# A change to a kernel

A Trainium2 kernel in raw Bass. Each change is traced through the code before it is run; then its result is given, and at the end why.

## The inputs

From the reference program:

~~~python
D_MODEL = 1024
BATCH = 1
SEQ = 512
DEPTH = 1
CHUNK = 64
NORM_EPS = 1e-6
D_FF = 2816
RWKV_HEADS = 16
RWKV_HEAD_DIM = 64
D_RWKV = RWKV_HEADS * RWKV_HEAD_DIM
DECAY_LORA = 64
AAA_LORA = 64
GATE_LORA = 128
GN_EPS = RWKV_HEAD_DIM * 1e-5
ATT_HEADS = 16
ATT_HEAD_DIM = 64
D_ATT = ATT_HEADS * ATT_HEAD_DIM
IDX_HEADS = 8
IDX_HEAD_DIM = 64
INDEX_TOPK = 256
Q_BLOCK = 128
RWKV_COLS = (D_RWKV, D_RWKV, D_RWKV, DECAY_LORA, AAA_LORA, GATE_LORA)
DSA_COLS = (D_ATT, D_ATT, D_ATT, IDX_HEADS * IDX_HEAD_DIM, IDX_HEAD_DIM, IDX_HEADS)
GATE_COLS = (D_MODEL, D_MODEL)
D_SHIFT = sum(RWKV_COLS)
D_IN = sum(RWKV_COLS) + sum(DSA_COLS) + sum(GATE_COLS)
kernel_name = "hybrid_rwkv7_dsa_macaron_block"
_drawn_inputs = setup_inputs
def setup_inputs(seed: int = 0) -> dict:
    key = jax.random.key(seed)
    keys = jax.random.split(key, 32)
    counter = [0]
    def next_key():
        kk = keys[counter[0]]
        counter[0] += 1
        return kk
    def normal(shape, scale):
        return scale * jax.random.normal(next_key(), shape, jnp.float32)
    def gain(shape):
        return 1.0 + normal(shape, 0.05)
    L = DEPTH
    return {
        'x': normal((BATCH, SEQ, D_MODEL), 1.0),
        'ffn1_norm': gain((L, D_MODEL)),
        'ffn1_w_gate': normal((L, D_MODEL, D_FF), D_MODEL ** -0.5),
        'ffn1_w_up': normal((L, D_MODEL, D_FF), D_MODEL ** -0.5),
        'ffn1_w_down': normal((L, D_FF, D_MODEL), D_FF ** -0.5),
        'mix_norm': gain((L, D_MODEL)),
        'w_in': normal((L, D_MODEL, D_IN), D_MODEL ** -0.5),
        'time_mix': jax.random.uniform(next_key(), (L, D_SHIFT), jnp.float32),
        'decay_lora': normal((L, DECAY_LORA, D_RWKV), 0.5 * DECAY_LORA ** -0.5),
        'decay_base': normal((L, D_RWKV), 1.0) - 1.0,
        'aaa_lora': normal((L, AAA_LORA, D_RWKV), 0.5 * AAA_LORA ** -0.5),
        'aaa_base': normal((L, D_RWKV), 0.5),
        'gate_lora': normal((L, GATE_LORA, D_RWKV), GATE_LORA ** -0.5),
        'k_k': 0.85 + normal((L, D_RWKV), 0.05),
        'k_a': gain((L, D_RWKV)),
        'r_k': normal((L, RWKV_HEADS, RWKV_HEAD_DIM), 0.1),
        'gn_weight': gain((L, D_RWKV)),
        'gn_bias': normal((L, D_RWKV), 0.01),
        'w_out_rwkv': normal((L, D_RWKV, D_MODEL), D_RWKV ** -0.5),
        'w_out_attn': normal((L, D_ATT, D_MODEL), D_ATT ** -0.5),
        'w_out': normal((L, D_MODEL, D_MODEL), D_MODEL ** -0.5),
        'ffn2_norm': gain((L, D_MODEL)),
        'ffn2_w_gate': normal((L, D_MODEL, D_FF), D_MODEL ** -0.5),
        'ffn2_w_up': normal((L, D_MODEL, D_FF), D_MODEL ** -0.5),
        'ffn2_w_down': normal((L, D_FF, D_MODEL), D_FF ** -0.5),
        'final_norm': gain((D_MODEL,)),
    }
def setup_inputs(seed=0):
    import zlib
    import numpy as np
    out = dict(_drawn_inputs(seed))
    spreads = {}
    factors = {'decay_lora': 3.526,
     'k_k': 27.494,
     'k_a': 3.677,
     'gn_weight': 4.157,
     'gn_bias': 23.648,
     'ffn2_norm': 2.869}
    for name, (base, spread) in spreads.items():
        noise = np.random.default_rng([zlib.crc32(name.encode()), seed]).standard_normal(out[name].shape)
        drawn = base * np.exp(spread * noise) if base else spread * noise
        out[name] = jnp.asarray(drawn.astype(out[name].dtype))
    for name, factor in factors.items():
        out[name] = (out[name] * factor).astype(out[name].dtype)
    return out
~~~

## The kernel

This version passes the check below. Parts that the changes do not touch are left out, as marked.

~~~python
from contextlib import ExitStack
import numpy as np
import concourse.bass as bass
import concourse.mybir as mybir
F32 = mybir.dt.float32
F32R = mybir.dt.float32r
ALU = mybir.AluOpType
ACT = mybir.ActivationFunctionType
AX = mybir.AxisListType
P = 128
T = 512
D = 1024
KD = D // P
D_FF = 2816
NF = D_FF // P
CH = 64
NCH = T // CH
HEADS = 16
HD = 64
PAIRS = HEADS // 2
# ... lines 21 to 31 left out
PHASES = [("f1", 2 * NF), ("d1", DBLK), ("idx", 8), ("att", 4 * PAIRS), ("ob", KD),
          ("rw", 4 * PAIRS), ("oa", KD), ("out", KD), ("f2", 2 * NF), ("d2", DBLK)]
FIRST, _at, USES, _use = {}, 0, {}, 0
for _n, _c in PHASES:
    FIRST[_n] = _at
    _at += _c
    USES[_n] = _use
# ... lines 39 to 48 left out
class Tally:
    def __init__(self, sem):
        self.sem, self.base, self.n, self.turn, self.per = sem, 0, 0, 0, 0
# ... lines 52 to 55 left out
    def value(self):
        return self.turn * self.per + (self.base + self.n) if self.per else self.base + self.n
    def enter(self, turn, per):
        self.base, self.n, self.turn, self.per = self.base + self.n, 0, turn, per
    def leave(self, turns):
        assert self.n == self.per, (self.n, self.per)
        self.base, self.n, self.turn, self.per = self.base + self.per * turns, 0, 0, 0
def build(nc, x_in, ws, par_in, cst_in, lora_in, glora_in, out, sa_dram, l_dram, pd_dram, t11_dram):
    with ExitStack() as ctx:
# ... lines 65 to 82 left out
        wend = fixed("wend", [P, PAIRS, NCH])
        R0 = (top[0] + 63) // 64 * 64
        K = 1024
# ... lines 86 to 109 left out
        top8 = at("top8", [P, 8], F32, R0 + 62 * K)
# ... lines 111 to 121 left out
        ra = at("ra", [P, PAIRS, T], F32, R0 + 48 * K)
        rb = at("rb", [P, PAIRS, T], F32, R0 + 64 * K)
        rk = at("rk", [P, PAIRS, T], F32, R0 + 80 * K)
        rr = at("rr", [P, PAIRS, T], F32, R0 + 96 * K)
        rv = at("rv", [P, PAIRS, T], F32, R0 + 112 * K)
# ... lines 127 to 152 left out
        rkw = at("rkw", [P, PAIRS, P], F32, Z)
# ... lines 154 to 166 left out
        hi_ready, lo_ready, block_done = sem("hi_ready"), sem("lo_ready"), sem("block_done")
        taken = [sem(f"taken{n}") for n in range(4)]
# ... lines 169 to 173 left out
        silu_ready, prod_ready, act_hi, act_lo = sem("silu_ready"), sem("prod_ready"), sem("act_hi"), sem("act_lo")
# ... lines 175 to 180 left out
        prob_ready, ptr, pt_taken, pv_done, y_hi, y_lo = (sem("prob_ready"), sem("ptr"), sem("pt_taken"),
                                                          sem("pv_done"), sem("y_hi"), sem("y_lo"))
        lora_loaded, lora_mm, lora_ready = sem("lora_loaded"), sem("lora_mm"), sem("lora_ready")
        shifted, kq_ready, kq_sq, kk_ss, kk_norm = (sem("shifted"), sem("kq_ready"), sem("kq_sq"), sem("kk_ss"),
                                                    sem("kk_norm"))
        scanned, decays, prepped, gate_kept, gate_out = (sem("scanned"), sem("decays"), sem("prepped"),
                                                         sem("gate_kept"), sem("gate_out"))
        l_a, l_b, l_mm, l_ready, l_kept = sem("l_a"), sem("l_b"), sem("l_mm"), sem("l_ready"), sem("l_kept")
# ... lines 189 to 191 left out
        c_mat, c_x, c_xs, c_u, c_us = sem("c_mat"), sem("c_x"), sem("c_xs"), sem("c_u"), sem("c_us")
        c_y, c_ys, c_s, c_ss = sem("c_y"), sem("c_ys"), sem("c_s"), sem("c_ss")
        rkw_ready, p_mean, p_sq, p_var, p_sd, p_ss = (sem("rkw_ready"), sem("p_mean"), sem("p_sq"), sem("p_var"),
                                                      sem("p_sd"), sem("p_ss"))
        p_bonus, p_gate, p_y, p_rk, p_diff = sem("p_bonus"), sem("p_gate"), sem("p_y"), sem("p_rk"), sem("p_diff")
        sga_loaded, merged, g_loaded = sem("sga_loaded"), sem("merged"), sem("g_loaded")
        settled = sem("settled")
        out_ready, out_kept = sem("out_ready"), sem("out_kept")
        block = ctx.enter_context(nc.Block())
        def settle(engine):
            engine.sem_inc(settled, 1)
        def halves(buf):
            return [buf[HD * h:HD * h + HD, :, HD * h:HD * h + HD] for h in (0, 1)]
        @block.sync
        def _(sp):
            sp.dma_start(x[:, :, :], x_in.rearrange("k p t -> p k t")).then_inc(x_loaded, 16)
            sp.dma_start(par[:, :], par_in).then_inc(params, 16)
            sp.dma_start(cst[:, :], cst_in).then_inc(params, 16)
# ... lines 210 to 215 stand in the diff
                    sp.dma_start(raw[:, u, :, :], ws[4 * i + u, :, :, :]).then_inc(loaded[u], 16)
            sp.wait_ge(out_ready, KD)
            sp.dma_start(out.rearrange("k p t -> p k t"), outt[:, :, :]).then_inc(out_kept, 16)
            sp.wait_ge(out_kept, 16)
# ... lines 220 to 225 left out
                                            whi[:, u % 2, :, :].bitcast(F32), ALU.subtract).then_inc(lo_ready, 1)
        @block.scalar
        def _(act):
            def split(first, per, i, u):
# ... lines 230 to 236 stand in the diff
                    if src_ready is not None:
                        act.wait_ge(x_done, src_ready + k + 1)
                    nc.scalar.activation(sq[:, k, :], x[:, k, :], ACT.Square).then_inc(n_sq, 1)
                act.wait_ge(n_var, which + 1)
# ... lines 241 to 245 left out
                    nc.scalar.copy(hhi[:, k, :], hn[:, k, :]).then_inc(h_hi, 1)
            def feed(name, j0):
                b0 = FIRST[name]
                with act.Fori(0, NF // 2) as i:
# ... lines 250 to 259 stand in the diff
                b0 = FIRST[name]
                if not last:
                    with act.Fori(0, 2) as i:
                        for u in range(12):
                            split(b0, 12, i, u + 1)
                else:
                    for u in range(2 * 12 - 1):
                        split(b0, 0, 0, u + 1)
            split(0, 0, 0, 0)
            act.wait_ge(x_loaded, 16)
            norm(0, None)
            feed("f1", 0)
            down("d1", False)
            norm(1, 0)
# ... lines 274 to 280 stand in the diff
                    nc.scalar.copy(ik[:, :], bank[0][:, :]).then_inc(taken[0], 1)
                elif u == 5:
                    nc.scalar.mul(iwt[:, :], bank[1][:, :], IW_SCALE).then_inc(taken[1], 1)
                else:
                    nc.scalar.copy(shl[:, u - 6, 1:T + 1], bank[u - 4][:, :]).then_inc(taken[u - 4], 1)
# ... lines 286 to 296 left out
            b0, t0 = FIRST["att"], USES["att"]
            with act.Fori(0, PAIRS // 2) as i:
                for pp in range(2):
# ... lines 300 to 313 stand in the diff
                        for q in range(NQ):
                            w = P * (q + 1)
# ... lines 316 to 331 stand in the diff
            with act.Fori(0, 2) as i:
                for u in range(4):
                    split(b0, 4, i, u + 1)
            for n in range(2 * KD):
# ... lines 336 to 342 stand in the diff
            b0, t0 = FIRST["rw"], USES["rw"]
            with act.Fori(0, PAIRS // 2) as i:
                for pp in range(2):
                    u = 4 * pp
# ... lines 347 to 362 stand in the diff
                    act.wait_ge(kk_ss, 2 * i + pp + 1)
                    nc.scalar.activation(t_sq[:, :], bank[4][:, :], ACT.Sqrt).then_inc(kk_norm, 1)
                    act.wait_ge(scanned, 2 * i + pp + 1)
                    nc.scalar.activation(rb[:, p, :], t_s[:, :], ACT.Exp, scale=DECAY_C).then_inc(decays, 1)
                    nc.scalar.activation(t_sm[:, :], t_sm[:, :], ACT.Exp, scale=-DECAY_C).then_inc(decays, 1)
                    nc.scalar.activation(t_s[:, :], t_s[:, :], ACT.Exp, scale=-DECAY_C).then_inc(decays, 1)
            act.wait_ge(prepped, PAIRS)
            act.wait_ge(zeroed, 2)
# ... lines 371 to 392 stand in the diff
            act.wait_ge(solved, 2)
            act.dma_start(pd_dram, tt[:, :, :, :]).then_inc(p_kept, 16)
            act.dma_start(t11_dram, t11[:, :, :]).then_inc(p_kept, 16)
            act.wait_ge(p_kept, 32)
            act.wait_ge(zeroed, 3)
            with act.Fori(0, NCH) as c:
# ... lines 399 to 405 stand in the diff
                            act.dma_start(pd[o:o + HALF, :, o:o + HALF],
                                          pd_dram[bass.ds(16 * c + 8 * h + g4, 4), k, :, :].rearrange("p s t -> s p t"))\
                                .then_inc(c_loaded, 16)
                        o = HD * h
                        act.dma_start(t11b[o:o + HALF, :, o:o + HALF],
                                      t11_dram[bass.ds(16 * c + 8 * h + g4, 4), :, :].rearrange("p a b -> a p b"))\
# ... lines 412 to 418 stand in the diff
                            nc.scalar.copy(d, src[HD * h:HD * h + HD, g4:g4 + 4, bass.ds(CH * c, CH)])\
                                .then_inc(c_act, 1)
                    act.wait_ge(c_g, it + 1)
# ... lines 422 to 428 stand in the diff
                                       bank[0][HD * h:HD * h + HD, :].rearrange("p (n s) -> p n s", n=4)
                                       [:, :, HD * h:HD * h + HD]).then_inc(c_ys, 1)
            act.wait_ge(c_ss, 2 * NCH)
            act.dma_start(glora[:, :], glora_in).then_inc(g_loaded, 16)
            for p in range(PAIRS):
                act.wait_ge(p_diff, p + 1)
                nc.scalar.activation(g_q[:, :], g_d[:, :], ACT.Square).then_inc(p_sq, 1)
                act.wait_ge(p_var, p + 1)
                nc.scalar.activation(g_r[:, :], g_r[:, :], ACT.Sqrt).then_inc(p_sd, 1)
# ... lines 438 to 444 stand in the diff
                for u in range(4):
                    split(b0, 4, i, u + 1)
                    act.wait_ge(merged, u + 1 + 4 * i)
                    settle(act)
                    nc.scalar.copy(yhi[:, 4 * i + u, :], mtmp[:, u % 2, :]).then_inc(y_hi, 1)
            b0 = FIRST["out"]
# ... lines 451 to 458 left out
        def _(dve):
# ... lines 460 to 485 left out
                        .then_inc(h_lo, 1)
            def feed(name, j0):
                b0 = FIRST[name]
# ... lines 489 to 496 stand in the diff
                        nc.vector.tensor_tensor(alo[:, 2 * i + jj, :], prod[:, :],
                                                ahi[:, 2 * i + jj, :].bitcast(F32), ALU.subtract).then_inc(act_lo, 1)
            def down(name):
# ... lines 500 to 513 stand in the diff
            down("d1")
# ... lines 515 to 521 stand in the diff
            dve.wait_ge(iwt_done, 1)
            nc.vector.tensor_copy(iw[:, :, :], bank[4][:, :].rearrange("p (n s) -> p n s", n=4)).then_inc(iw_ready, 1)
            dve.wait_ge(iw_ready, 1)
# ... lines 525 to 537 left out
            for q in range(1, NQ):
# ... lines 539 to 541 left out
                for _ in range(TOPK // 8):
                    chain(nc.vector.max(top8[:, :], work[:, q - 1, 0:w]))
                    chain(nc.vector.match_replace(work[:, q - 1, 0:w], top8[:, :], work[:, q - 1, 0:w], NEG))
# ... lines 545 to 548 left out
            b0, t0 = FIRST["att"], USES["att"]
            per = 2 * 2 * 5
            with dve.Fori(0, PAIRS // 2) as i:
# ... lines 552 to 564 stand in the diff
                                dve.wait_ge(logit, 3 * head + max(q, 1))
                            src = bank[(4, 4, 5, 6)[q]][:, (P if q == 1 else 0):(P if q == 1 else 0) + w]
                            settle(dve)
# ... lines 568 to 572 left out
                        dve.wait_ge(exped, 4 * head + 4)
# ... lines 574 to 579 left out
                    nc.vector.tensor_tensor(ylo[:, p, :], bank[7][:, :], yhi[:, p, :].bitcast(F32), ALU.subtract)\
                        .then_inc(y_lo, 1)
            step.leave(PAIRS // 2)
# ... lines 583 to 589 stand in the diff
            nc.vector.memset(sh[:, :, 0:1], 0.0).then_inc(zeroed, 1)
            t0 = USES["rw"]
            per = 2 * (3 + 2 + 1 + 2 + 2 + 3)
            with dve.Fori(0, PAIRS // 2) as i:
                step.enter(i, per)
# ... lines 595 to 609 stand in the diff
                    chain(nc.vector.tensor_tensor_scan(t_s[:, :], resets, rb[:, p, :], 0.0, ALU.mult, ALU.add))
                    nc.vector.tensor_tensor(t_sm[:, :], t_s[:, :], rb[:, p, :], ALU.subtract).then_inc(scanned, 1)
                    chain(nc.vector.tensor_scalar(t_d[:, :], rk[:, p, :], -1.0, par[:, bass.ds(PAR["k_a"] + p, 1)],
# ... lines 613 to 619 stand in the diff
                    chain(nc.vector.tensor_tensor(t_sq[:, :], t_kk[:, :], rk[:, p, :], ALU.mult))
                    dve.wait_ge(decays, 6 * i + 3 * pp + 3)
                    chain(nc.vector.tensor_tensor(rk[:, p, :], t_d[:, :], rb[:, p, :], ALU.mult))
                    chain(nc.vector.tensor_tensor(rb[:, p, :], t_sq[:, :], rb[:, p, :], ALU.mult))
                    nc.vector.scalar_tensor_tensor(out=ra[:, p, :], in0=t_kk[:, :], scalar=-1.0, in1=t_sm[:, :],
                                                   op0=ALU.mult, op1=ALU.mult)
                    nc.vector.tensor_tensor(rr[:, p, :], rr[:, p, :], t_s[:, :], ALU.mult)
# ... lines 627 to 644 stand in the diff
            for t in range(1, HALF):
                rows = bass.AP(ls, ls[:, t, 0:1].offset, [list(ls[:, 0, 0:1].ap[0]), [HALF * CH + HALF, 2], [0, t], [1, t]])
                chain(nc.vector.tensor_tensor(tprod[:, :, 0:t, 0:t], rows, tt[:, :, 0:t, 0:t], ALU.mult))
# ... lines 648 to 653 left out
            dve.sem_inc(zeroed, 1)
            def four(b):
                return bank[b][:, :].rearrange("p (n s) -> p n s", n=4)
            with dve.Fori(0, NCH) as c:
                step.enter(c, 2)
# ... lines 659 to 665 stand in the diff
                                .then_inc(c_dve, 1)
                    for n, dst in enumerate((vt, bt, kt)):
                        dve.wait_ge(c_tr, 3 * it + n + 1)
                        nc.vector.tensor_copy(dst[:, :, :], four(n)).then_inc(c_us, 1)
                    for n, (dst, mask) in enumerate(((m_rb, incl), (m_ak, strict), (m_rk, incl))):
                        dve.wait_ge(c_gram, 3 * it + n + 1)
                        nc.vector.tensor_tensor(dst[:, :, :], four(3 + n), mask.unsqueeze(1).to_broadcast([P, 4, P]),
                                                ALU.mult).then_inc(c_us, 1)
                    dve.wait_ge(c_ag, it + 1)
# ... lines 675 to 687 stand in the diff
                dve.wait_ge(p_mean, p + 1)
                nc.vector.scalar_tensor_tensor(out=g_d[:, :], in0=bank[4][:, :], scalar=-1.0 / HD, in1=ra[:, p, :],
                                               op0=ALU.mult, op1=ALU.add).then_inc(p_diff, 1)
# ... lines 691 to 707 left out
            b0 = FIRST["oa"]
            dve.wait_ge(sga_loaded, 16 * KD)
            per = 4
            with dve.Fori(0, 2) as i:
# ... lines 712 to 721 stand in the diff
                    chain(nc.vector.tensor_tensor(ylo[:, m, :], mtmp[:, u % 2, :], yhi[:, m, :].bitcast(F32),
                                                  ALU.subtract))
            step.leave(2)
            dve.sem_inc(y_lo, KD)
            b0 = FIRST["out"]
# ... lines 727 to 733 stand in the diff
            norm(2, "ffn2_norm", 3 * KD)
            feed("f2", NF)
            down("d2")
            norm(3, "final_norm", 0)
        @block.tensor
        def _(pe):
            def products(u, acc, hi, lo, tiles, first, last):
# ... lines 741 to 746 left out
                ins.then_inc(block_done, 1)
            def project(first, per, i, u, hi, lo):
                pe.wait_ge(lo_ready, first + u + 1 + per * i)
# ... lines 750 to 754 left out
                    pe.wait_ge(h_lo, h0 + KD)
            def feed(name, j0):
                b0 = FIRST[name]
# ... lines 758 to 771 stand in the diff
                            products(u, bank[m][:, :], ahi, alo, range(8 * k, min(8 * k + 8, NF)), k == 0, k == 2)
            pe.wait_ge(params, 32)
            norm(0, 0)
            feed("f1", 0)
            down("d1", NF)
# ... lines 777 to 790 stand in the diff
                if n == 0:
                    pe.wait_ge(iw_ready, 1)
                if n >= 4:
                    pe.wait_ge(relu_ready, n - 3)
                nc.tensor.matmul(bank[4 + n % 4][:, 0:P * (q + 1)], iq[o:o + HD, hd // 2, P * q:P * q + P],
                                 ik[o:o + HD, 0:P * (q + 1)], start=True, stop=True).then_inc(sc_done, 1)
            b0, t0 = FIRST["att"], USES["att"]
# ... lines 798 to 817 stand in the diff
                            ins = nc.tensor.matmul(bank[(4, 4, 5, 6)[q]][:, c0:c0 + w], qs[o:o + HD, pp, P * q:P * q + P],
                                                   ks[o:o + HD, pp, 0:w], start=True, stop=True)
                            if q != 0:
                                ins.then_inc(logit, 1)
                        for kt_, (lo_q, bk, c0) in enumerate([(0, 4, 0), (1, 5, 0), (2, 6, 0), (3, 6, 2 * P)]):
                            pe.wait_ge(prob_ready, 4 * head + 4)
                            for q in range(lo_q, NQ):
                                ins = nc.tensor.transpose(bank[bk][:, c0 + P * (q - lo_q):c0 + P * (q - lo_q) + P],
                                                          prob[:, q, P * kt_:P * kt_ + P], ident)
                            if kt_ != 2:
# ... lines 828 to 843 stand in the diff
            for n in range(2 * KD):
                if n >= 4:
                    pe.wait_ge(lora_ready, n - 3)
                m = n // 2
                nc.tensor.matmul(bank[4 + n % 4][:, :], lora[:, n % 2, P * m:P * m + P], lx[:, :],
                                 start=True, stop=True).then_inc(lora_mm, 1)
            b0, t0 = FIRST["rw"], USES["rw"]
            pe.wait_ge(lora_ready, 2 * KD)
# ... lines 852 to 869 stand in the diff
                    ins.then_inc(l_mm, 1)
            def group(b, terms):
                for n in range(4):
                    for k, (lhs, rhs) in enumerate(terms):
# ... lines 874 to 887 stand in the diff
                        ins.then_inc(c_tr, 1)
                    pe.wait_ge(c_act, 4 * it + 4)
                    group(3, [(b_bd, r_bd)]).then_inc(c_gram, 1)
                    group(4, [(k_bd, a_bd)]).then_inc(c_gram, 1)
                    group(5, [(k_bd, r_bd)]).then_inc(c_gram, 1)
                    pe.wait_ge(c_loaded, 128 * it + 128)
                    group(6, [(l21, pd)]).then_inc(c_g, 1)
                    pe.wait_ge(c_gs, it + 1)
# ... lines 896 to 902 stand in the diff
                    group(0, [(state[g], r_bd), (m_u, m_rb), (vt, m_rk)]).then_inc(c_y, 1)
                    group(1, [(bt, m_u), (kt, vt)]).then_inc(c_s, 1)
# ... lines 905 to 911 stand in the diff
                    pe.wait_ge(p_y, p)
                nc.tensor.matmul(bank[4][:, :], headsum, ra[:, p, :], start=True, stop=True).then_inc(p_mean, 1)
                nc.tensor.matmul(bank[7][:, :], glora[:, P * p:P * p + P], xg[:, :], start=True, stop=True)\
# ... lines 915 to 917 left out
                pe.wait_ge(p_sq, p + 1)
                nc.tensor.matmul(bank[5][:, :], headsum, g_q[:, :], start=True, stop=True).then_inc(p_ss, 1)
            b0, t0 = FIRST["oa"], USES["oa"]
# ... lines 921 to 933 stand in the diff
            down("d2", 2 * NF)
            norm(3, 0)
def _tiles(w):
# ... lines 937 to 984 left out
def program():
# ... lines 986 to 991 left out
    scratch = [nc.dram_tensor(n, s, F32, kind="Internal").ap() for n, s in
               (("sa_dram", (KD, P, T)), ("l_dram", (NCH, 2, CH, PAIRS, CH)), ("pd_dram", (P, 2, HALF, HALF)),
# ... lines 994 to 1000 left out
~~~

## The check

Each version is built for the chip and then run in the instruction-level simulator with its race detector on. The run must end, and the outputs must be finite and agree with the reference within bounds. A version can fail by a data race, a semaphore race, a deadlock, NaN or inf, wrong values, a read of memory that it has not written, or a refusal by the build. The simulator fills memory that was never written with NaN and refuses most reads of bytes that still belong to an earlier tile. The race detector takes semaphore waits and drains, with what follows from them, as order. Queue order serves between TensorE's matmuls and transposes, except in the row-tile case below; on another engine it does not order a compute instruction's write after an earlier compute instruction's read, whatever the distance. It also counts as data races, when nothing orders them, two engines on one PSUM bank and 32-partition quadrant, reads included; two matmuls from different row tiles of one tiling mode into one bank and quadrant; and two Pool instructions in which different Q7 cores both read or both write the same 16 partitions, the cores being counted from each operand's start partition. A wait on an engine's compute instruction covers its earlier compute instructions. Most reads of SBUF or PSUM bytes last written under another tensor's name are refused, padding included.

## Change 1, to the kernel above

~~~diff
--- before.py
+++ after.py
@@ -210,6 +210,9 @@
             for u in range(4):
                 sp.dma_start(raw[:, u, :, :], ws[u, :, :, :]).then_inc(loaded[u], 16)
             sp.dma_start(lora[:, :, :], lora_in).then_inc(lora_loaded, 16)
+            for s in (block_done, *taken, act_lo, ptr, pt_taken, pv_done, y_lo, shifted, gate_out, kk_norm,
+                      l_mm, l_ready, l_kept, c_s, c_mat, c_y, c_ys, prod_ready, prod_ready):
+                sp.sem_inc(s, 1)
             with sp.Fori(1, NBLK // 4) as i:
                 for u in range(4):
                     sp.wait_ge(lo_ready, 4 * i + u - 3)
@@ -230,7 +233,7 @@
                 b = first + u
                 act.wait_ge(loaded[b % 4], 16 * (b // 4 + 1) + 4 * per * i)
                 if b >= 2 or per:
-                    act.wait_ge(block_done, b - 1 + per * i)
+                    act.wait_ge(block_done, b + per * i)
                 nc.scalar.copy(whi[:, b % 2, :, :], raw[:, b % 4, :, :]).then_inc(hi_ready, 1)
             def norm(which, src_ready):
                 for k in range(KD):
@@ -250,10 +253,10 @@
                     for jj in range(2):
                         u = 2 * jj
                         split(b0, 4, i, u + 1)
-                        act.wait_ge(block_done, b0 + u + 1 + 4 * i)
+                        act.wait_ge(block_done, 1 + b0 + u + 1 + 4 * i)
                         nc.scalar.activation(silu_g[:, :], bank[u][:, :], ACT.Silu).then_inc(silu_ready, 1)
                         split(b0, 4, i, u + 2)
-                        act.wait_ge(prod_ready, 1 + j0 + jj + 1 + 2 * i)
+                        act.wait_ge(prod_ready, 2 + j0 + jj + 1 + 2 * i)
                         settle(act)
                         nc.scalar.copy(ahi[:, 2 * i + jj, :], prod[:, :]).then_inc(act_hi, 1)
             def down(name, last):
@@ -274,7 +277,7 @@
             b0 = FIRST["idx"]
             for u in range(8):
                 split(b0, 0, 0, u + 1)
-                act.wait_ge(block_done, b0 + u + 1)
+                act.wait_ge(block_done, 1 + b0 + u + 1)
                 if u < 4:
                     nc.scalar.copy(iq[:, u, :], bank[u][:, :]).then_inc(taken[u], 1)
                 elif u == 4:
@@ -300,14 +303,14 @@
                     u = 4 * pp
                     p, np_ = 2 * i + pp, 2 * i + pp
                     split(b0, 8, i, u + 1)
-                    act.wait_ge(block_done, b0 + u + 1 + 8 * i)
+                    act.wait_ge(block_done, 1 + b0 + u + 1 + 8 * i)
                     nc.scalar.mul(qs[:, pp, :], bank[0][:, :], HD ** -0.5).then_inc(taken[0], 1)
                     split(b0, 8, i, u + 2)
-                    act.wait_ge(block_done, b0 + u + 2 + 8 * i)
+                    act.wait_ge(block_done, 1 + b0 + u + 2 + 8 * i)
                     nc.scalar.copy(ks[:, pp, :], bank[1][:, :]).then_inc(taken[1], 1)
                     split(b0, 8, i, u + 3)
                     split(b0, 8, i, u + 4)
-                    act.wait_ge(block_done, b0 + u + 4 + 8 * i)
+                    act.wait_ge(block_done, 1 + b0 + u + 4 + 8 * i)
                     nc.scalar.activation(sgb[:, p, :], bank[3][:, :], ACT.Sigmoid).then_inc(taken[3], 1)
                     for hh in range(2):
                         act.wait_ge(negmax, 4 * i + 2 * pp + hh + 1)
@@ -316,16 +319,16 @@
                             nc.scalar.activation(prob[:, q, 0:w], prob[:, q, 0:w], ACT.Exp,
                                                  bias=rmax[:, 4 + q:5 + q],
                                                  accum_out=rmax[:, 8 + q:9 + q]).then_inc(exped, 1)
-                        act.wait_ge(pv_done, 4 * i + 2 * pp + hh)
+                        act.wait_ge(pv_done, 1 + 4 * i + 2 * pp + hh)
                         for n, (a, b, bk) in enumerate([(0, 4, 4), (1, 3, 5), (2, 3, 6)]):
-                            act.wait_ge(ptr, 12 * i + 6 * pp + 3 * hh + n + 1)
+                            act.wait_ge(ptr, 1 + 12 * i + 6 * pp + 3 * hh + n + 1)
                             if n < 2:
                                 nc.scalar.copy(probt[:, n, P * n:T], bank[bk][:, 0:P * (4 - n)])\
                                     .then_inc(pt_taken, 1)
                             else:
                                 nc.scalar.copy(probt[:, 2, 2 * P:T], bank[6][:, 0:2 * P]).then_inc(pt_taken, 1)
                                 nc.scalar.copy(probt[:, 3, 3 * P:T], bank[6][:, 2 * P:3 * P]).then_inc(pt_taken, 1)
-                    act.wait_ge(pv_done, 4 * i + 2 * pp + 2)
+                    act.wait_ge(pv_done, 1 + 4 * i + 2 * pp + 2)
                     settle(act)
                     nc.scalar.copy(yhi[:, p, :], bank[7][:, :]).then_inc(y_hi, 1)
             b0 = FIRST["ob"]
@@ -336,7 +339,7 @@
                 m, which = n // 2, n % 2
                 act.wait_ge(lora_mm, n + 1)
                 if n == 0:
-                    act.wait_ge(block_done, FIRST["rw"])
+                    act.wait_ge(block_done, 1 + FIRST["rw"])
                 dst = (rb, rk)[which]
                 nc.scalar.activation(dst[:, m, :], bank[4 + n % 4][:, :], ACT.Sigmoid,
                                      bias=gain(("decay_base", "aaa_base")[which], m)).then_inc(lora_ready, 1)
@@ -347,16 +350,16 @@
                     p = 2 * i + pp
                     for s in range(3):
                         split(b0, 8, i, u + s + 1)
-                        act.wait_ge(block_done, b0 + u + s + 1 + 8 * i)
-                        act.wait_ge(shifted, 6 * i + 3 * pp)
+                        act.wait_ge(block_done, 1 + b0 + u + s + 1 + 8 * i)
+                        act.wait_ge(shifted, 1 + 6 * i + 3 * pp)
                         if pp == 0 and s == 0:
                             act.wait_ge(zeroed, 1)
                         nc.scalar.copy(sh[:, s, 1:T + 1], bank[s][:, :]).then_inc(taken[s], 1)
                     split(b0, 8, i, u + 4)
-                    act.wait_ge(block_done, b0 + u + 4 + 8 * i)
-                    act.wait_ge(gate_out, 32 * i + 16 * pp)
+                    act.wait_ge(block_done, 1 + b0 + u + 4 + 8 * i)
+                    act.wait_ge(gate_out, 1 + 32 * i + 16 * pp)
                     nc.scalar.activation(gt[:, :], bank[3][:, :], ACT.Sigmoid).then_inc(taken[3], 1)
-                    act.wait_ge(taken[3], t0 + pp + 1 + 2 * i)
+                    act.wait_ge(taken[3], 1 + t0 + pp + 1 + 2 * i)
                     act.dma_start(sa_dram[p, :, :], gt[:, :]).then_inc(gate_out, 16)
                     act.wait_ge(kq_ready, 2 * i + pp + 1)
                     nc.scalar.activation(t_sq[:, :], t_kk[:, :], ACT.Square).then_inc(kq_sq, 1)
@@ -371,22 +374,22 @@
             with act.Fori(0, NCH) as c:
                 for g in range(2):
                     it = 2 * c + g
-                    act.wait_ge(l_mm, it)
+                    act.wait_ge(l_mm, 1 + it)
                     settle(act)
                     for h, d in enumerate(halves(a_l)):
                         nc.scalar.copy(d, ra[HD * h:HD * h + HD, 4 * g:4 * g + 4, bass.ds(CH * c, CH)])\
                             .then_inc(l_a, 1)
-                    act.wait_ge(l_mm, it + 1)
-                    act.wait_ge(l_kept, 32 * it)
+                    act.wait_ge(l_mm, 1 + it + 1)
+                    act.wait_ge(l_kept, 1 + 32 * it)
                     for h in range(2):
                         nc.scalar.copy(lst[HD * h:HD * h + HD, :, :], bank[0][HD * h:HD * h + HD, :]
                                        .rearrange("p (n s) -> p n s", n=4)[:, :, HD * h:HD * h + HD])\
                             .then_inc(l_ready, 1)
-                    act.wait_ge(l_ready, 2 * it + 2)
+                    act.wait_ge(l_ready, 1 + 2 * it + 2)
                     for h in range(2):
                         act.dma_start(l_dram[c, h, :, 4 * g:4 * g + 4, :], lst[HD * h:HD * h + HD, :, :])\
                             .then_inc(l_kept, 16)
-            act.wait_ge(l_kept, 16 * 4 * NCH)
+            act.wait_ge(l_kept, 1 + 16 * 4 * NCH)
             for n in range(2 * NCH):
                 act.dma_start(ls[8 * n:8 * n + 8, :, :], l_dram[n // 2, n % 2].rearrange("t p s -> p t s"))\
                     .then_inc(ls_loaded, 16)
@@ -399,7 +402,7 @@
                 for g in range(2):
                     it = 2 * c + g
                     g4 = 4 * g
-                    act.wait_ge(c_mat, it)
+                    act.wait_ge(c_mat, 1 + it)
                     for h in range(2):
                         for k in range(2):
                             o = HD * h + HALF * k
@@ -412,7 +415,7 @@
                             .then_inc(c_loaded, 16)
                         act.dma_start(l21[o + HALF:o + CH, :, o:o + HALF],
                                       l_dram[c, h, HALF:CH, g4:g4 + 4, 0:HALF]).then_inc(c_loaded, 16)
-                    act.wait_ge(c_y, it)
+                    act.wait_ge(c_y, 1 + it)
                     settle(act)
                     for dst, src in ((a_bd, ra), (r_bd, rr)):
                         for h, d in enumerate(halves(dst)):
@@ -422,7 +425,7 @@
                     nc.scalar.copy(m_g[:, :, :], bank[6][:, :].rearrange("p (n s) -> p n s", n=4)).then_inc(c_gs, 1)
                     act.wait_ge(c_x, it + 1)
                     nc.scalar.copy(m_x[:, :, :], bank[6][:, :].rearrange("p (n s) -> p n s", n=4)).then_inc(c_xs, 1)
-                    act.wait_ge(c_y, it + 1)
+                    act.wait_ge(c_y, 1 + it + 1)
                     settle(act)
                     for h in range(2):
                         nc.scalar.copy(ra[HD * h:HD * h + HD, g4:g4 + 4, bass.ds(CH * c, CH)],
@@ -438,7 +441,7 @@
                 act.wait_ge(p_y, p + 1)
                 nc.scalar.copy(hhi[:, p, :], g_c[:, :]).then_inc(h_hi, 1)
             b0 = FIRST["oa"]
-            act.wait_ge(gate_out, 16 * KD)
+            act.wait_ge(gate_out, 1 + 16 * KD)
             for k in range(KD):
                 act.dma_start(sga[:, k, :], sa_dram[k, :, :]).then_inc(sga_loaded, 16)
             with act.Fori(0, 2) as i:
@@ -489,8 +492,8 @@
                 with dve.Fori(0, NF // 2) as i:
                     for jj in range(2):
                         dve.wait_ge(silu_ready, j0 + jj + 1 + 2 * i)
-                        dve.wait_ge(block_done, b0 + 2 * jj + 2 + 4 * i)
-                        dve.wait_ge(act_lo, j0 + jj + 2 * i)
+                        dve.wait_ge(block_done, 1 + b0 + 2 * jj + 2 + 4 * i)
+                        dve.wait_ge(act_lo, 1 + j0 + jj + 2 * i)
                         nc.vector.tensor_tensor(prod[:, :], silu_g[:, :], bank[2 * jj + 1][:, :], ALU.mult)\
                             .then_inc(prod_ready, 1)
                         dve.wait_ge(act_hi, j0 + jj + 1 + 2 * i)
@@ -500,14 +503,13 @@
                 b0 = FIRST[name]
                 with dve.Fori(0, 2) as i:
                     for m in range(4):
-                        dve.wait_ge(block_done, b0 + 3 * m + 3 + 12 * i)
+                        dve.wait_ge(block_done, 1 + b0 + 3 * m + 3 + 12 * i)
                         xm = x[:, 4 * i + m, :]
                         nc.vector.scalar_tensor_tensor(out=xm, in0=bank[m][:, :], scalar=0.5, in1=xm,
                                                        op0=ALU.mult, op1=ALU.add).then_inc(x_done, 1)
                         dve.wait_ge(x_done, X0[name] + m + 1 + 4 * i)
                         dve.sem_inc(taken[m], 1)
             X0 = {"d1": 0, "d2": 2 * KD}
-            nc.vector.memset(top8[:, :], 0.0).then_inc(prod_ready, 1)
             dve.wait_ge(params, 32)
             norm(0, "ffn1_norm", 0)
             feed("f1", 0)
@@ -515,7 +517,7 @@
             norm(1, "mix_norm", KD)
             chain(nc.vector.memset(shl[:, :, 0:1], 0.0))
             for s in range(2):
-                dve.wait_ge(taken[2 + s], USES["idx"] + 2)
+                dve.wait_ge(taken[2 + s], 1 + USES["idx"] + 2)
                 chain(nc.vector.tensor_tensor(shd[:, s, :], shl[:, s, 0:T], shl[:, s, 1:T + 1], ALU.subtract))
                 nc.vector.scalar_tensor_tensor(out=shd[:, s, :], in0=shd[:, s, :], scalar=gain("time_mix", 24 + s),
                                                in1=shl[:, s, 1:T + 1], op0=ALU.mult, op1=ALU.add).then_inc(lx_raw, 1)
@@ -552,13 +554,13 @@
                 step.enter(i, per)
                 for pp in range(2):
                     p = 2 * i + pp
-                    dve.wait_ge(block_done, b0 + 4 * pp + 3 + 8 * i)
+                    dve.wait_ge(block_done, 1 + b0 + 4 * pp + 3 + 8 * i)
                     nc.vector.tensor_copy(vf[:, pp, :], bank[2][:, :]).then_inc(taken[2], 1)
                     dve.wait_ge(vt_done, 2 * i + pp + 1)
                     nc.vector.tensor_copy(vs[:, pp, :], bank[7][:, :]).then_inc(vs_ready, 1)
                     for hh in range(2):
                         head = 4 * i + 2 * pp + hh
-                        dve.wait_ge(ptr, 3 * head)
+                        dve.wait_ge(ptr, 1 + 3 * head)
                         for q in range(NQ):
                             w = P * (q + 1)
                             if q != 1:
@@ -583,7 +585,7 @@
             b0 = FIRST["ob"]
             with dve.Fori(0, 2) as i:
                 for u in range(4):
-                    dve.wait_ge(block_done, b0 + u + 1 + 4 * i)
+                    dve.wait_ge(block_done, 1 + b0 + u + 1 + 4 * i)
                     m = sgb[:, 4 * i + u, :]
                     nc.vector.tensor_tensor(m, m, bank[u][:, :], ALU.mult).then_inc(taken[u], 1)
             dve.wait_ge(lora_mm, 2 * KD)
@@ -595,15 +597,15 @@
                 for pp in range(2):
                     p = 2 * i + pp
                     for s, dst in enumerate((rr[:, p, :], t_k[:, :], rv[:, p, :])):
-                        dve.wait_ge(taken[s], t0 + pp + 1 + 2 * i)
-                        dve.wait_ge(shifted, 6 * i + 3 * pp + s)
+                        dve.wait_ge(taken[s], 1 + t0 + pp + 1 + 2 * i)
+                        dve.wait_ge(shifted, 1 + 6 * i + 3 * pp + s)
                         chain(nc.vector.tensor_tensor(t_d[:, :], sh[:, s, 0:T], sh[:, s, 1:T + 1], ALU.subtract))
                         mix = PAR["time_mix"] + 8 * s
                         nc.vector.scalar_tensor_tensor(out=dst, in0=t_d[:, :],
                                                        scalar=par[:, bass.ds(mix + p, 1)],
                                                        in1=sh[:, s, 1:T + 1], op0=ALU.mult, op1=ALU.add)\
                             .then_inc(shifted, 1)
-                    dve.wait_ge(shifted, 6 * i + 3 * pp + 3)
+                    dve.wait_ge(shifted, 1 + 6 * i + 3 * pp + 3)
                     nc.vector.tensor_scalar(t_kk[:, :], t_k[:, :], par[:, bass.ds(PAR["k_k"] + p, 1)], None, ALU.mult)\
                         .then_inc(kq_ready, 1)
                     dve.wait_ge(lora_ready, 2 * KD)
@@ -613,7 +615,7 @@
                                                   ALU.add, ALU.mult))
                     chain(nc.vector.scalar_tensor_tensor(out=t_d[:, :], in0=t_d[:, :], scalar=1.0, in1=t_k[:, :],
                                                          op0=ALU.add, op1=ALU.mult))
-                    dve.wait_ge(kk_norm, 2 * i + pp + 1)
+                    dve.wait_ge(kk_norm, 1 + 2 * i + pp + 1)
                     chain(nc.vector.tensor_scalar(t_sq[:, :], t_sq[:, :], 1e-12, None, ALU.max))
                     chain(nc.vector.reciprocal(t_sq[:, :], t_sq[:, :]))
                     chain(nc.vector.tensor_tensor(t_kk[:, :], t_kk[:, :], t_sq[:, :], ALU.mult))
@@ -627,18 +629,18 @@
                     chain(nc.vector.tensor_copy(wend[:, p, :], t_s[:, CH - 1:T:CH]))
                     dve.sem_inc(prepped, 1)
             step.leave(PAIRS // 2)
-            dve.wait_ge(gate_out, 16 * PAIRS)
+            dve.wait_ge(gate_out, 1 + 16 * PAIRS)
             chain(nc.vector.memset(a_l[:, :, :], 0.0))
             nc.vector.memset(b_l[:, :, :], 0.0).then_inc(zeroed, 1)
             dve.wait_ge(zeroed, 2)
             with dve.Fori(0, NCH) as c:
                 for g in range(2):
                     it = 2 * c + g
-                    dve.wait_ge(l_mm, it)
+                    dve.wait_ge(l_mm, 1 + it)
                     for h, d in enumerate(halves(b_l)):
                         nc.vector.tensor_copy(d, rb[HD * h:HD * h + HD, 4 * g:4 * g + 4, bass.ds(CH * c, CH)])\
                             .then_inc(l_b, 1)
-            dve.wait_ge(l_mm, 2 * NCH)
+            dve.wait_ge(l_mm, 1 + 2 * NCH)
             chain(nc.vector.memset(tt[:, :, :, :], 0.0))
             chain(nc.vector.memset(tt[:, :, :, :].rearrange("p k a b -> p k (a b)")[:, :, 0::HALF + 1], 1.0))
             dve.wait_ge(ls_loaded, 16 * 2 * NCH)
@@ -659,7 +661,7 @@
                 for g in range(2):
                     it = 2 * c + g
                     g4 = 4 * g
-                    dve.wait_ge(c_s, it)
+                    dve.wait_ge(c_s, 1 + it)
                     for dst, src in ((b_bd, rb), (k_bd, rk), (v_bd, rv)):
                         for h, d in enumerate(halves(dst)):
                             nc.vector.tensor_copy(d, src[HD * h:HD * h + HD, g4:g4 + 4, bass.ds(CH * c, CH)])\
@@ -675,13 +677,13 @@
                     nc.vector.tensor_tensor(m_p[:, :, :], pd[:, :, :], four(7), ALU.add).then_inc(c_mat, 1)
                     dve.wait_ge(c_u, it + 1)
                     nc.vector.tensor_copy(m_u[:, :, :], four(7)).then_inc(c_us, 1)
-                    dve.wait_ge(c_s, it + 1)
+                    dve.wait_ge(c_s, 1 + it + 1)
                     chain(nc.vector.tensor_tensor(state[g][:, :, :], state[g][:, :, :], four(1), ALU.add))
                     nc.vector.tensor_tensor(state[g][:, :, :], state[g][:, :, :],
                                             wend[:, g4:g4 + 4, bass.ds(c, 1)].to_broadcast([P, 4, P]), ALU.mult)\
                         .then_inc(c_ss, 1)
             step.leave(NCH)
-            dve.wait_ge(c_ys, 4 * NCH)
+            dve.wait_ge(c_ys, 1 + 4 * NCH)
             for p in range(PAIRS):
                 nc.vector.tensor_scalar(rkw[:, p, :], headsum, gain("r_k", p), None, ALU.mult).then_inc(rkw_ready, 1)
             for p in range(PAIRS):
@@ -712,10 +714,10 @@
                 step.enter(i, per)
                 for u in range(4):
                     m = 4 * i + u
-                    dve.wait_ge(block_done, b0 + u + 1 + 4 * i)
+                    dve.wait_ge(block_done, 1 + b0 + u + 1 + 4 * i)
                     nc.vector.tensor_tensor(mtmp[:, u % 2, :], sga[:, m, :], bank[u][:, :], ALU.mult)\
                         .then_inc(taken[u], 1)
-                    dve.wait_ge(taken[u], USES["oa"] + 1 + i)
+                    dve.wait_ge(taken[u], 1 + USES["oa"] + 1 + i)
                     nc.vector.tensor_tensor(mtmp[:, u % 2, :], mtmp[:, u % 2, :], sgb[:, m, :], ALU.add)\
                         .then_inc(merged, 1)
                     dve.wait_ge(y_hi, PAIRS + u + 1 + 4 * i)
@@ -727,7 +729,7 @@
             with dve.Fori(0, 2) as i:
                 for u in range(4):
                     xm = x[:, 4 * i + u, :]
-                    dve.wait_ge(block_done, b0 + u + 1 + 4 * i)
+                    dve.wait_ge(block_done, 1 + b0 + u + 1 + 4 * i)
                     nc.vector.tensor_tensor(xm, xm, bank[u][:, :], ALU.add).then_inc(x_done, 1)
                     dve.wait_ge(x_done, KD + u + 1 + 4 * i)
                     dve.sem_inc(taken[u], 1)
@@ -758,14 +760,14 @@
                 with pe.Fori(0, NF // 2) as i:
                     for u in range(4):
                         if u % 2 == 0:
-                            pe.wait_ge(prod_ready, j0 + u // 2 + 2 * i)
+                            pe.wait_ge(prod_ready, 2 + j0 + u // 2 - 1 + 2 * i)
                         project(b0, 4, i, u, hhi, hlo)
             def down(name, a0):
                 b0, t0 = FIRST[name], USES[name]
-                pe.wait_ge(act_lo, a0)
+                pe.wait_ge(act_lo, 1 + a0)
                 with pe.Fori(0, 2) as i:
                     for m in range(4):
-                        pe.wait_ge(taken[m], t0 + i)
+                        pe.wait_ge(taken[m], 1 + t0 + i)
                         for k in range(3):
                             u = 3 * m + k
                             pe.wait_ge(lo_ready, b0 + u + 1 + 12 * i)
@@ -777,14 +779,14 @@
             norm(1, KD)
             b0, t0 = FIRST["idx"], USES["idx"]
             for u in range(8):
-                pe.wait_ge(taken[u % 4], t0 + u // 4)
+                pe.wait_ge(taken[u % 4], 1 + t0 + u // 4)
                 project(b0, 0, 0, u, hhi, hlo)
-            pe.wait_ge(taken[1], t0 + 2)
+            pe.wait_ge(taken[1], 1 + t0 + 2)
             for q in range(NQ):
                 ins = nc.tensor.transpose(bank[4][:, P * q:P * q + P], iwt[:, P * q:P * q + P], ident)
             ins.then_inc(iwt_done, 1)
-            pe.wait_ge(taken[0], t0 + 2)
-            pe.wait_ge(taken[3], t0 + 1)
+            pe.wait_ge(taken[0], 1 + t0 + 2)
+            pe.wait_ge(taken[3], 1 + t0 + 1)
             for n in range(3 * IDX_HEADS):
                 q, hd = n // IDX_HEADS + 1, n % IDX_HEADS
                 o = HD * (hd % 2)
@@ -798,20 +800,20 @@
             with pe.Fori(0, PAIRS // 2) as i:
                 for pp in range(2):
                     for u in range(4):
-                        pe.wait_ge(taken[u], t0 + pp + 2 * i)
+                        pe.wait_ge(taken[u], 1 + t0 + pp + 2 * i)
                         project(b0, 8, i, 4 * pp + u, hhi, hlo)
-                    pe.wait_ge(taken[2], t0 + pp + 1 + 2 * i)
-                    pe.wait_ge(y_lo, 2 * i + pp)
+                    pe.wait_ge(taken[2], 1 + t0 + pp + 1 + 2 * i)
+                    pe.wait_ge(y_lo, 1 + 2 * i + pp)
                     pe.wait_ge(relu_ready, 3 * IDX_HEADS)
                     for q in range(NQ):
                         ins = nc.tensor.transpose(bank[7][:, P * q:P * q + P], vf[:, pp, P * q:P * q + P], ident)
                     ins.then_inc(vt_done, 1)
-                    pe.wait_ge(taken[0], t0 + pp + 1 + 2 * i)
-                    pe.wait_ge(taken[1], t0 + pp + 1 + 2 * i)
+                    pe.wait_ge(taken[0], 1 + t0 + pp + 1 + 2 * i)
+                    pe.wait_ge(taken[1], 1 + t0 + pp + 1 + 2 * i)
                     for hh in range(2):
                         o = HD * hh
                         head = 4 * i + 2 * pp + hh
-                        pe.wait_ge(pt_taken, 4 * head)
+                        pe.wait_ge(pt_taken, 1 + 4 * head)
                         for q in range(NQ):
                             w = P * (q + 1)
                             c0 = P if q == 1 else 0
@@ -828,16 +830,16 @@
                                 ins.then_inc(ptr, 1)
                         if hh == 0:
                             pe.wait_ge(vs_ready, 2 * i + pp + 1)
-                        pe.wait_ge(pt_taken, 4 * head + 4)
+                        pe.wait_ge(pt_taken, 1 + 4 * head + 4)
                         for kt_ in range(NQ):
                             ins = nc.tensor.matmul(bank[7][o:o + HD, P * kt_:T], vs[:, pp, P * kt_ + o:P * kt_ + o + HD],
                                                    probt[:, kt_, P * kt_:T], start=(kt_ == 0), stop=(kt_ == NQ - 1))
                         ins.then_inc(pv_done, 1)
             b0, t0 = FIRST["ob"], USES["ob"]
-            pe.wait_ge(y_lo, PAIRS)
+            pe.wait_ge(y_lo, 1 + PAIRS)
             with pe.Fori(0, 2) as i:
                 for u in range(4):
-                    pe.wait_ge(taken[u], t0 + i)
+                    pe.wait_ge(taken[u], 1 + t0 + i)
                     project(b0, 4, i, u, yhi, ylo)
             pe.wait_ge(lx_ready, 3)
             pe.wait_ge(lora_loaded, 16)
@@ -852,18 +854,18 @@
             with pe.Fori(0, PAIRS // 2) as i:
                 for pp in range(2):
                     for u in range(4):
-                        pe.wait_ge(taken[u], t0 + pp + 2 * i)
+                        pe.wait_ge(taken[u], 1 + t0 + pp + 2 * i)
                         project(b0, 8, i, 4 * pp + u, hhi, hlo)
                     pe.wait_ge(kq_sq, 2 * i + pp + 1)
-                    pe.wait_ge(kk_norm, 2 * i + pp)
+                    pe.wait_ge(kk_norm, 1 + 2 * i + pp)
                     nc.tensor.matmul(bank[4][:, :], headsum, t_sq[:, :], start=True, stop=True).then_inc(kk_ss, 1)
-            pe.wait_ge(taken[0], t0 + 8)
+            pe.wait_ge(taken[0], 1 + t0 + 8)
             with pe.Fori(0, NCH) as c:
                 for g in range(2):
                     it = 2 * c + g
                     pe.wait_ge(l_a, 2 * it + 2)
                     pe.wait_ge(l_b, 2 * it + 2)
-                    pe.wait_ge(l_ready, 2 * it)
+                    pe.wait_ge(l_ready, 1 + 2 * it)
                     for n in range(4):
                         ins = nc.tensor.matmul(bank[0][:, P * n:P * n + P], a_l[:, n, :], b_l[:, n, :],
                                                start=True, stop=True)
@@ -874,14 +876,14 @@
                         ins = nc.tensor.matmul(bank[b][:, P * n:P * n + P], lhs[:, n, :], rhs[:, n, :],
                                                start=k == 0, stop=k == len(terms) - 1)
                 return ins
-            pe.wait_ge(taken[1], t0 + 8)
-            pe.wait_ge(taken[2], t0 + 8)
-            pe.wait_ge(taken[3], t0 + 8)
+            pe.wait_ge(taken[1], 1 + t0 + 8)
+            pe.wait_ge(taken[2], 1 + t0 + 8)
+            pe.wait_ge(taken[3], 1 + t0 + 8)
             with pe.Fori(0, NCH) as c:
                 for g in range(2):
                     it = 2 * c + g
                     pe.wait_ge(c_dve, 6 * it + 6)
-                    pe.wait_ge(c_ys, 2 * it)
+                    pe.wait_ge(c_ys, 1 + 2 * it)
                     for n, src in enumerate((v_bd, b_bd, k_bd)):
                         for j in range(4):
                             ins = nc.tensor.transpose(bank[n][:, P * j:P * j + P], src[:, j, :], ident)
@@ -896,7 +898,7 @@
                     group(7, [(t11b, m_g)]).then_inc(c_ag, 1)
                     pe.wait_ge(c_us, 7 * it + 6)
                     group(6, [(a_bd, state[g]), (m_ak, vt)]).then_inc(c_x, 1)
-                    pe.wait_ge(c_mat, it + 1)
+                    pe.wait_ge(c_mat, 1 + it + 1)
                     pe.wait_ge(c_xs, it + 1)
                     group(7, [(m_p, m_x)]).then_inc(c_u, 1)
                     pe.wait_ge(c_us, 7 * it + 7)
@@ -905,7 +907,7 @@
                     pe.wait_ge(c_ss, it + 1)
             for p in range(PAIRS):
                 if p == 0:
-                    pe.wait_ge(c_ys, 4 * NCH)
+                    pe.wait_ge(c_ys, 1 + 4 * NCH)
                     pe.wait_ge(rkw_ready, PAIRS)
                     pe.wait_ge(g_loaded, 16)
                 else:
@@ -921,13 +923,13 @@
             pe.wait_ge(h_lo, 3 * KD)
             with pe.Fori(0, 2) as i:
                 for u in range(4):
-                    pe.wait_ge(taken[u], t0 + i)
+                    pe.wait_ge(taken[u], 1 + t0 + i)
                     project(b0, 4, i, u, hhi, hlo)
             b0, t0 = FIRST["out"], USES["out"]
-            pe.wait_ge(y_lo, PAIRS + KD)
+            pe.wait_ge(y_lo, 1 + PAIRS + KD)
             with pe.Fori(0, 2) as i:
                 for u in range(4):
-                    pe.wait_ge(taken[u], t0 + i)
+                    pe.wait_ge(taken[u], 1 + t0 + i)
                     project(b0, 4, i, u, yhi, ylo)
             norm(2, 3 * KD)
             feed("f2", NF)
~~~

### Trace

1. The diff in order.
   - SP, after the lora DMA: one `sem_inc` on each listed semaphore, `prod_ready` last and twice.
   - ACT `split`: `block_done` threshold `b - 1` becomes `b`.
   - ACT `feed`: `block_done` +1, `prod_ready` base 1 becomes 2.
   - ACT idx, att, lora, rw: +1 on `block_done`, `pv_done`, `ptr`, `shifted`, `gate_out`, `taken[3]`.
   - ACT scan parts: +1 on `l_mm`, `l_kept`, `l_ready`, `c_mat`, `c_y`, `gate_out`.
   - DVE: +1 on `block_done`, `act_lo`, `taken`, `ptr`, `shifted`, `kk_norm`, `gate_out`, `l_mm`, `c_s`, `c_ys`.
   - DVE start: `nc.vector.memset(top8[:, :], 0.0).then_inc(prod_ready, 1)` removed.
   - PE: `prod_ready` threshold `j0 + u // 2 + 2 * i` becomes `2 + j0 + u // 2 - 1 + 2 * i`; +1 on `act_lo`, `taken`, `y_lo`, `pt_taken`, `kk_norm`, `l_ready`, `c_ys`, `c_mat`.
   - No buffer address, bank or shape changes.

2. Does the removed memset leave `top8` unwritten? The use is `nc.vector.max(top8[:, :], work...)` followed by `match_replace(... top8 ...)`. `max` writes all eight columns under that name before the read. The data side closes; only the increment of `prod_ready` was load-bearing.

3. Can the bias cause a hang? SP's increments stand after eight DMA issues that wait for nothing, and before the first `sp.wait_ge(lo_ready, ...)`. They therefore always run. Each listed semaphore has base 1 (`prod_ready` 2). In `down`, `pe.wait_ge(act_lo, 1 + a0)` with `a0 = NF` = 22 asks for 23, which is one from SP and 22 from DVE. In the last chunk `it = 15`, `c_ys` asks for 1 + 30. After it, `1 + 4 * NCH` = 33 against one plus 32. These balance, as does `gate_out`, `1 + 16 * KD` = 129. No hang follows.

4. Can an SP increment mix with PE's on `block_done`? `split` at first=0, u=2 waits for 2, originally 1. If SP were unordered with PE, the set {SP, block 0} or {block 0, block 1} would meet it. The order must be sought at PE's first step. `feed("f1", 0)`, i=0, u=0: `pe.wait_ge(prod_ready, 2 + 0 + 0 - 1 + 0)` asks for 1, before `project`. The first DVE product needs `block_done >= 1 + 0 + 0 + 2` = 3, and DVE cannot get there while PE has finished no block. So only SP's first `prod_ready` increment can meet this wait. It stands after the increments of all the other semaphores in the SP list, so every PE `block_done` increment comes after SP's `block_done` increment. `split` at u=1, which now asks for 1, is met by SP's first for the same reason.

5. Do the other biased semaphores inherit that order? `taken`, `act_lo`, `ptr`, `pt_taken`, `pv_done`, `shifted`, `y_lo` and the chunk semaphores have their own increments only after PE blocks. Those blocks follow the wait of step 4. `gate_out` and `l_kept` are DMA semaphores and now start at 1. The Trainium skill's DMA page asks for a semaphore that is dedicated to DMA, zero at its first DMA use, and waited on in multiples of 16. Here the 1 is in place before the first such DMA, and thresholds such as `1 + 32 * it` ask for that 1 plus whole completions. The sums are sound, though the advice is broken. Whether the builder refuses this is not shown.

6. `prod_ready` itself has two SP increments and DVE's products. PE's step 4 wait orders the rest only after the first of the two. Is the second ordered with DVE's first product? Follow PE: u=0 passes at count 1 and blocks 0 and 1 run, since only even u waits. Nothing here waits for SP's second increment. Blocks 0 and 1 use `loaded[0]` and `loaded[1]`, whose DMAs were issued before the list. After block 1, `block_done` is 3. DVE then has `silu_ready` 1, and `act_lo >= 1 + 0` is met by SP's earlier increment. It issues `tensor_tensor(prod...)` with `.then_inc(prod_ready, 1)`. No chain runs from SP's second increment to this one.

7. Which wait sees it? PE, i=0, u=2: `2 + 0 + 1 - 1 + 0` = 2. The count 2 can be {SP first, SP second} or {SP first, DVE product 1}. Both are possible, because product 1 needs only blocks 0 and 1, which PE has already issued when it stands at u=2. So two unordered increments can meet this wait. In the kernel before the change the same wait asked for 1, and that came from the DVE memset, with every product behind it on DVE.

8. Do the other `prod_ready` waits close? ACT, jj=0, asks for 2 + 0 + 0 + 1 = 3. Three increments without SP's second would need product 2, which waits for `act_lo >= 2`. That increment follows `act_hi`, which ACT issues after this very wait. So it needs both SP increments and product 1. PE at i=1, u=0 asks for 3: SP's two and product 1, or SP's first with products 1 and 2. Product 2 sits behind ACT's wait for 3, so it comes after SP's second increment. From there the order is total. Only the wait for 2 is open.

9. Does the ambiguity damage data? Block 2 writes `bank[2]` while product 1 reads `bank[1]`, and the original demanded no product there either. With either meeting set, the values are the same and no memory access loses its order.

10. Weighing. The bias sums balance, and the first `prod_ready` increment, placed behind those of all the other semaphores in the list, orders nearly everything. The exception is the duplicate: PE's wait for 2 at i=0, u=2 may be met by SP's second increment or DVE's first product. That structure is present on every schedule, though in time SP would normally be far ahead. A check of semaphore order is forecast to report it; values would otherwise be right. A pass remains possible if the check judges only the increments that actually arrived first.

Verdict before the run: it fails with a semaphore race (chance of passing: 24 in 100).

### Result

The version failed with a semaphore race.

~~~text
SemaphoreRace: DVE (I-1681) increments semaphore 123:prod_ready from 2 to 3 and is not ordered after PE (I-3682)'s wait for it >= 2, which can be met by SP (I-172) (incremented it to 2) and also by this update: on hardware the wait may pass after either.
~~~

## Trying a fix

Steps 6 and 7 already found it: SP (I-172) is the second `prod_ready` increment, PE (I-3682) waits for 2 at `i` = 0, `u` = 2, and DVE (I-1681) is product 1, there the third increment. A repair can put both SP increments before product 1, which needs PE's first blocks.

~~~diff
--- before.py
+++ after.py
@@ -774,4 +774,5 @@
                             products(u, bank[m][:, :], ahi, alo, range(8 * k, min(8 * k + 8, NF)), k == 0, k == 2)
             pe.wait_ge(params, 32)
+            pe.wait_ge(prod_ready, 2)
             norm(0, 0)
             feed("f1", 0)
~~~

Before any block, only SP's two increments can meet the new wait for 2, since every product needs blocks 0 and 1. Product 1 then follows both, so the loop's waits for 1 and 2 are safe and its thresholds stay. SP waits for nothing before its list, so no deadlock arises. No count or space changes. The remaining risk is a second fault that this message hid, perhaps on a DMA semaphore that starts at 1; it weighs little. Chance of passing: 88 in 100.

The patched version passed the check.

The pass confirms that PE's wait for both SP increments, ahead of its first block, closes the reported race; the patched version was not run on a chip. It cures the fault and keeps every bias of the change on SP. PE's start now waits for SP's second increment as well as the first. `dve.wait_ge(prod_ready, 2)` ahead of DVE's `feed("f1", 0)` would be another place; it was not run.

## Why change 1 failed

The rule comes from the message: a wait must not be meetable by either of two increments that nothing orders. In the earlier kernel the bias was a memset on DVE, the engine that also makes the products, so bias and products came from one engine in order.

On a chip the data would likely be unharmed: with either meeting, block 2 goes to `bank[2]` while the product reads `bank[1]`, and the earlier wait required no product there. Not run.

The trace in hindsight. Steps 6 and 7 decided it, and they hold. The counts 23, 31, 33 and 129 recompute, as do the thresholds of 3 in step 8.

The `bank[2]` destination in step 9 rests partly on left-out lines of `project`, though ACT reads `bank[u]` for it. The doubt in step 5 about `gate_out` and `l_kept` starting at 1 is settled for build and simulator, because the patched version still starts them so on SP. What a chip does with a start of 1 was not run here.

To carry over. When a semaphore's starting bias is moved to another engine, find for each wait every set of increments that can meet it. Where a wait can be met by the second increment of a bias of two or by the producer's own first one, ordering the producer's after that second increment or after the wait closes it; an order after the first increment of the bias is not enough.
